# A change to a kernel

A Trainium2 kernel in raw Bass. Each change is traced through the code before it is run; then its result is given, and at the end why.

## The inputs

From the reference program:

~~~python
D_MODEL = 1024
BATCH = 1
SEQ = 1024
DEPTH = 1
N_META = 16
HEAD_DIM = 64
CONF_HEADS = 8
SC_HEADS = 8
CONF_W = CONF_HEADS * HEAD_DIM
SC_W = SC_HEADS * HEAD_DIM
MIX_W = CONF_W + SC_W
PROJ_W = 2 * CONF_W + 3 * SC_W
CONF_KERNEL = 31
SC_KERNEL = 3
N_GROUPS = 4
EXPERTS_PER_GROUP = 8
N_EXPERTS = N_GROUPS * EXPERTS_PER_GROUP
TOP_K_EXPERT = 2
D_EXPERT = 512
MOE_BLOCK = 256
EPS = 1e-6
kernel_name = "hymba_conformer_shortconv_hier_moe"
_drawn_inputs = setup_inputs
def setup_inputs(seed: int = 0) -> dict:
    key = jax.random.key(seed)
    ks = jax.random.split(key, 20)
    f32 = jnp.float32
    nrm = lambda k, shape, scale: jax.random.normal(k, shape, f32) * scale
    return {
        "x": nrm(ks[0], (BATCH, SEQ, D_MODEL), 1.0),
        "meta_tokens": nrm(ks[1], (N_META, D_MODEL), 1.0),
        "norm_mix_g": 1.0 + nrm(ks[2], (DEPTH, D_MODEL), 0.02),
        "w_in": nrm(ks[3], (DEPTH, D_MODEL, PROJ_W), D_MODEL ** -0.5),
        "conf_dw_w": nrm(ks[4], (DEPTH, CONF_KERNEL, CONF_W), CONF_KERNEL ** -0.5),
        "conf_dw_b": nrm(ks[5], (DEPTH, CONF_W), 0.02),
        "conf_ln_g": 1.0 + nrm(ks[6], (DEPTH, CONF_W), 0.02),
        "conf_ln_b": nrm(ks[7], (DEPTH, CONF_W), 0.02),
        "sc_conv_w": nrm(ks[8], (DEPTH, SC_KERNEL, SC_W), SC_KERNEL ** -0.5),
        "w_out": nrm(ks[9], (DEPTH, MIX_W, D_MODEL), MIX_W ** -0.5),
        "norm_ffn_g": 1.0 + nrm(ks[10], (DEPTH, D_MODEL), 0.02),
        "w_router_group": nrm(ks[11], (DEPTH, D_MODEL, N_GROUPS), D_MODEL ** -0.5),
        "b_router_group": nrm(ks[12], (DEPTH, N_GROUPS), 0.01),
        "w_router_expert": nrm(ks[13], (DEPTH, D_MODEL, N_EXPERTS), D_MODEL ** -0.5),
        "b_router_expert": nrm(ks[14], (DEPTH, N_EXPERTS), 0.01),
        "w_exp_gate": nrm(ks[15], (DEPTH, N_EXPERTS, D_MODEL, D_EXPERT), D_MODEL ** -0.5),
        "w_exp_up": nrm(ks[16], (DEPTH, N_EXPERTS, D_MODEL, D_EXPERT), D_MODEL ** -0.5),
        "w_exp_down": nrm(ks[17], (DEPTH, N_EXPERTS, D_EXPERT, D_MODEL), D_EXPERT ** -0.5),
        "final_norm_g": 1.0 + nrm(ks[18], (D_MODEL,), 0.02),
    }
def setup_inputs(seed=0):
    import zlib
    import numpy as np
    out = dict(_drawn_inputs(seed))
    spreads = {}
    factors = {'conf_ln_g': 3.148,
     'conf_ln_b': 3.46,
     'norm_ffn_g': 2.668,
     'b_router_group': 5.206,
     'b_router_expert': 5.513,
     'final_norm_g': 2.913}
    for name, (base, spread) in spreads.items():
        noise = np.random.default_rng([zlib.crc32(name.encode()), seed]).standard_normal(out[name].shape)
        drawn = base * np.exp(spread * noise) if base else spread * noise
        out[name] = __import__('jax').numpy.asarray(drawn.astype(out[name].dtype))
    for name, factor in factors.items():
        out[name] = (out[name] * factor).astype(out[name].dtype)
    return out
~~~

## The kernel

This version passes the check below. Parts that the changes do not touch are left out, as marked.

~~~python
import concourse.bass as bass
from concourse import mybir
from concourse.alu_op_type import AluOpType as ALU
ACT = mybir.ActivationFunctionType
AX = mybir.AxisListType
F32 = mybir.dt.float32
F32R = mybir.dt.float32r
I32 = mybir.dt.int32
U32 = mybir.dt.uint32
P = 128
D = 1024
KD = D // P
META = 16
SEQ = 1024
NT = SEQ // P
TG = META + SEQ
CW = 512
NJ = CW // P
TAPS, STAPS = 31, 3
HELP = 12
PAD = TAPS - 1 - META
ROLES = 5
GL, UU, CC, VV, BB = range(ROLES)
NX = 4
BLK = [(0, 348), (348, 346), (694, 346)]
NCH = TAPS + 3 + STAPS
CB, LG, LB, SW = TAPS, TAPS + 1, TAPS + 2, TAPS + 3
NG, NEG = 4, 8
NE = NG * NEG
NL = NG + NE
F = 512
KF = F // P
GUC, DNC = 8, 4
NC = GUC + DNC
AHEAD = DNC
RING = 6
MAXB = 2 * SEQ // P
MAX_LAST = NE + MAXB - 2
SLOTS = MAX_LAST + 4
EPS = 1e-6
OOB = 4096
class Tally:
    def __init__(self, eng, sem):
        self.eng, self.sem, self.n, self.term = eng, sem, 0, None
    def value(self):
        return self.n if self.term is None else self.term + self.n
    def step(self, ins):
        ins.then_inc(self.sem, 1)
        self.n += 1
        self.eng.wait_ge(self.sem, self.value())
    def loop(self, i, per, first=0):
        self.saved, self.per, self.first = self.n, per, first
        self.term = (i - first) * per if first else i * per
    def end(self, trips):
        assert self.n - self.saved == self.per, (self.n - self.saved, self.per)
        self.n = self.saved + self.per * trips
        self.term = None
def trunk(nc, x, meta, w_in, chan, g_mix, w_out, g_ffn, w_rt, b_rt, w_gate, w_up, w_down, g_fin, out):
    hn_rows = nc.dram_tensor("hn_rows", (SEQ, D), F32).ap()
    y_rows = nc.dram_tensor("y_rows", (2 * SEQ, D), F32).ap()
    R1, R2, R3, R4, ST, SM = 0, 66560, 107520, 140288, 157056, 206208
    base0 = (nc.sbuf_base + 31) // 32 * 32
    def at(name, shape, dt, offset):
        return nc.alloc_sbuf_tensor_at(name, shape, dt, offset=base0 + offset)
    class Bump:
        def __init__(self, start, end):
            self.o, self.end = start, end
        def __call__(self, name, shape, dt=F32):
            n = 4
            for s in shape[1:]:
                n *= s
            t = at(name, shape, dt, self.o)
            self.o += (n + 31) // 32 * 32
            assert self.o <= self.end, (name, self.o, self.end)
            return t
# ... lines 76 to 97 left out
    x_res = r("x_res", [P, 2, D])
    std = at("std", [P, 2, 512], F32, r.o)
    rstd = at("rstd", [P, 2, 512], F32, r.o + 4096)
    hn = r("hn", [P, 2, D])
    hn_t = r("hn_t", [P, KD, P])
    g_ffn_b = r("g_ffn_b", [P, D])
    r = Bump(R4, ST)
    tri = r("tri", [P, P])
    ones = r("ones", [P, P])
    tri_r = r("tri_r", [P, P], F32R)
    ones_r = r("ones_r", [P, P], F32R)
    iota_r = r("iota_r", [P, P])
    iota_s = r("iota_s", [P, SLOTS])
    part = r("part", [P, 1])
    rev = r("rev", [P, NEG])
    thr = r("thr", [P, 7, NE])
    asg_id = r("asg_id", [P, 2, NT])
    a1 = r("a1", [P, NT, NG, NEG])
    a2 = r("a2", [P, NT, NG, NEG])
    a12 = r("a12", [P, NT, NE], F32R)
    dest = r("dest", [P, NT, NE])
    prod = r("prod", [P, NT, NE])
    more = r("more", [P, 7, NE])
    b_sq = r("b_sq", [P, D])
    r = Bump(R2, R3)
    one_r = r("one_r", [P, 2 * NT, P], F32R)
    one_s = r("one_s", [P, 2 * NT, SLOTS])
    val_s = r("val_s", [P, 2 * NT, 3, SLOTS], F32R)
    g_sh = r("g_sh", [P, NT, NG])
    g_ex = r("g_ex", [P, NT, NG])
    g_one = r("g_one", [P, NT, NG])
    g_key = r("g_key", [P, NT, NG])
    sel = r("sel", [P, NT, NEG])
# ... lines 131 to 136 left out
    wk_hi = r("wk_hi", [P, 2, NT], F32R)
    wk_lo = r("wk_lo", [P, 2, NT], F32R)
    w_inv = r("w_inv", [P, SLOTS])
    dd = r("dd", [P, 2, NT])
    dd_i = r("dd_i", [P, 2, NT], I32)
    sl_i = r("sl_i", [P, 2, NT], I32)
    ro_i = r("ro_i", [P, 2, NT], I32)
    sl_f = r("sl_f", [P, 2, NT])
    ro_f = r("ro_f", [P, 2, NT])
    nblk = r("nblk", [P, NE])
    s_end = r("s_end", [P, NE])
    s_beg = r("s_beg", [P, NE])
    junk = r("junk", [P, NE])
    tab = r("tab", [P, 1])
    raw = at("raw", [P, ST // 4 + NC * D], F32, R1)
    ring = [at(f"ring{i}", [P, 2, D], F32R, R1 + NC * D * 4 + 8 * D * i if i < 2 else R2 + 8 * D * (i - 2)) for i in range(RING)]
    xt_hi = at("xt_hi", [P, KD, P], F32R, R2 + 8 * D * (RING - 2))
    xt_lo = at("xt_lo", [P, KD, P], F32R, R2 + 8 * D * (RING - 2) + D * 4)
    r = Bump(R4, ST)
    ht_hi = r("ht_hi", [P, KF, P], F32R)
# ... lines 157 to 163 left out
    f_sq = r("f_sq", [P, D])
    g_fin_b = at("g_fin_b", [P, D], F32, R2 + 8 * D * (RING - 2))
    stage = at("stage", [P, NC, D], F32, ST)
    tap_mul = [at(f"tap_mul{i}", [P, SEQ], F32, ST + (1 + i) * D * 4) for i in range(2)]
    tap_sum = at("tap_sum", [P, SEQ], F32, ST + 3 * D * 4)
    r = Bump(SM, SM + 6624)
    ident = r("ident", [P, P])
    ones_cw = r("ones_cw", [P, P])
    chan_sb = r("chan_sb", [P, NJ * NCH])
    logit = r("logit", [P, NT, NL])
    w_rt_sb = r("w_rt_sb", [P, KD, NL])
    b_rt_b = r("b_rt_b", [P, NL])
    stat = r("stat", [P, 3, 32])
    eps = r("eps", [P, 1])
    gidx = r("gidx", [P, SLOTS], I32)
    sidx = r("sidx", [P, SLOTS], I32)
    wgt = r("wgt", [P, SLOTS])
    gidx_cur = r("gidx_cur", [P, 1], I32)
    sidx_cur = r("sidx_cur", [P, 1], I32)
    slot_expert = r("slot_expert", [1, SLOTS], I32)
    slot_even = r("slot_even", [1, SLOTS], I32)
    expert_last = r("expert_last", [1, NE], I32)
    ps = nc.alloc_psum_tensor("ps", [P, 8, 512], F32)
    def sem(name):
        return nc.alloc_semaphore(name)
    param_in = [sem(f"param_in{i}") for i in range(5)]
    g2_in = sem("g2_in")
    g3_in = sem("g3_in")
# ... lines 192 to 195 left out
    hn_out = [sem(f"hn_out{i}") for i in range(2)]
# ... lines 197 to 227 left out
    ml_done = sem("ml_done")
    op_done = sem("op_done")
    h_done = sem("h_done")
    hroot = sem("hroot")
    hn_done = sem("hn_done")
    hturned = sem("hturned")
    hnt_done = sem("hnt_done")
    rt_done = sem("rt_done")
    lg_done = sem("lg_done")
    exp_in = sem("exp_in")
    exp_out = sem("exp_out")
    a_ready = sem("a_ready")
    ranks = sem("ranks")
    inv_in = sem("inv_in")
    inv_out = sem("inv_out")
    tab_in = sem("tab_in")
    tab_out = sem("tab_out")
    tables = sem("tables")
    part_h = sem("part_h")
    part_l = sem("part_l")
    used = sem("used")
    idx_ok = sem("idx_ok")
    xg_zero = sem("xg_zero")
    gathered = sem("gathered")
    xt_done = sem("xt_done")
    xt_h = sem("xt_h")
    xt_l = sem("xt_l")
    sil_done = sem("sil_done")
    hid_done = sem("hid_done")
    ht_done = sem("ht_done")
    ht_h = sem("ht_h")
# ... lines 259 to 266 left out
    EV_A, EV_D = 6, 9
    WO_SLOT = [5, 6, 7, 8, 9, 10, 11, 0]
    A0C, BC, FC = 0, 9, 17
    def bank(q, b):
        return ps[:, (3 * q + b) % 8, :]
    def rows(t):
        return mix[:, :, bass.ds(t * P, P)] if not isinstance(t, int) else mix[:, :, t * P:(t + 1) * P]
    def raw_chunk(even, c):
        if isinstance(even, int):
            o = even * (ST // 4) + c * D
            return raw[:, o:o + D]
        return raw[:, bass.ds(even * (ST // 4) + c * D, D)]
    def half(h):
        return slice(512 * h, 512 * h + 512)
    def quarter(q):
        return slice(256 * q, 256 * q + 256)
    def split8(ap):
        return ap.rearrange("p (k c) -> p k c", c=P)
# ... lines 285 to 287 left out
    def _(sp):
        sp.wait_ge(meta_zero, 1)
        sp.dma_start(x_in[0:META, 0, :], meta).then_inc(x_full[0], 16)
        sp.dma_start(g_mix_b[:], g_mix.partition_broadcast(P)).then_inc(param_in[0], 16)
        for n in range(1, NX):
            sp.dma_start(x_in[:, n, :], x[(n - 1) * P:n * P, :]).then_inc(x_full[n], 16)
        sp.dma_start(stage[:, GL, :], w_in[GL]).then_inc(wi_full[GL], 16)
        for n in range(NX, NT + 1):
            if n == NT:
                sp.dma_start(stage[:, UU, :], w_in[UU]).then_inc(wi_full[UU], 16)
            sp.wait_ge(scaled, n - NX + 1)
            sp.dma_start(x_in[:, n % NX, :], x[(n - 1) * P:n * P, :]).then_inc(x_full[n % NX], 16)
        sp.dma_start(chan_sb[:], chan).then_inc(param_in[1], 16)
        for q in (CC, VV, BB):
            sp.dma_start(stage[:, q, :], w_in[q]).then_inc(wi_full[q], 16)
        for k in range(KD - 1):
            sp.dma_start(stage[:, WO_SLOT[k], :], w_out[k * P:(k + 1) * P, :]).then_inc(wo_full[k], 16)
        sp.dma_start(w_rt_sb[:], w_rt.rearrange("(k p) n -> p k n", p=P)).then_inc(param_in[2], 16)
        sp.dma_start(b_rt_b[:], b_rt.partition_broadcast(P)).then_inc(param_in[3], 16)
        with sp.Fori(0, NJ - 1) as j:
            for q in range(ROLES):
                sp.wait_ge(wi_l, ROLES * j + q + 1)
                sp.dma_start(stage[:, q, :], w_in[bass.ds(ROLES * j + ROLES + q, 1)].rearrange("a p n -> (a p) n")).then_inc(wi_full[q], 16)
        sp.wait_ge(wi_l, ROLES * NJ)
        sp.dma_start(stage[:, WO_SLOT[7], :], w_out[7 * P:8 * P, :]).then_inc(wo_full[7], 16)
        sp.wait_ge(proj, NJ * ROLES * 3)
        sp.dma_start(g_ffn_b[:], g_ffn.partition_broadcast(P)).then_inc(g2_in, 16)
        for t in range(2):
            sp.dma_start(x_res[:, t, :], x[t * P:(t + 1) * P, :]).then_inc(xr_full[t], 16)
        def load_chunk(e, c, even):
            if c < GUC:
                src, k, q = (w_up if c % 2 else w_gate), KD, c // 2
            else:
                src, k, q = w_down, KF, c - GUC
            if isinstance(e, int):
                ap = src[e].rearrange("(p k) f -> p (k f)", k=k)
            else:
                ap = src[bass.ds(e, 1)].rearrange("a (p k) f -> (a p) (k f)", k=k)
            if not isinstance(e, int) or e:
                sp.wait_ge(st_full[c], e * 16)
            sp.dma_start(raw_chunk(even, c), ap[:, q * D:(q + 1) * D]).then_inc(st_full[c], 16)
# ... lines 329 to 332 left out
        with sp.Fori(0, 3) as i:
            for par in range(2):
                sp.wait_ge(hn_done, 2 * i + par + 1)
                sp.dma_start(hn_rows[bass.ds((2 * i + par) * P, P), :], hn[:, par, :]).then_inc(hn_out[par], 16)
                sp.dma_start(x_res[:, par, :], x[bass.ds((2 * i + par + 2) * P, P), :]).then_inc(xr_full[par], 16)
        for t in (6, 7):
            sp.wait_ge(hn_done, t + 1)
            sp.dma_start(hn_rows[t * P:(t + 1) * P, :], hn[:, t % 2, :]).then_inc(hn_out[t % 2], 16)
        sp.wait_ge(op_done, NT)
        for c in range(NC):
            load_chunk(1, c, 0)
        sp.wait_ge(tables, 1)
        def last_slot(e):
            return sp.value_load(expert_last[0:1, bass.ds(e, 1)] if not isinstance(e, int) else expert_last[0:1, e:e + 1],
                                 min_val=0, max_val=MAX_LAST)
        def load_gate_up(e, even):
            slot = last_slot(e - 2)
            for c in range(GUC):
                sp.wait_ge(part_l, slot * NC + c + 1)
                load_chunk(e, c, even)
        def load_down(e, even):
            slot = last_slot(e - 2)
            for c in range(GUC, NC):
                sp.wait_ge(part_l, slot * NC + NC + c + 1)
                load_chunk(e, c, even)
# ... lines 358 to 366 left out
        last = sp.value_load(expert_last[0:1, NE - 1:NE], min_val=NE - 1, max_val=MAX_LAST)
        sp.wait_ge(xt_l, last + 2)
        sp.wait_ge(used, last * NC + GUC - DNC)
        sp.dma_start(g_fin_b[:], g_fin.partition_broadcast(P)).then_inc(g3_in, 16)
        sp.wait_ge(y_out, last * 16 + 16)
        for t in range(NT):
            for k in range(2):
                sp.dma_start(ys[:, t, k, :], y_rows[k * SEQ + t * P:k * SEQ + (t + 1) * P, :]).then_inc(ys_full[t], 16)
        for t in range(NT):
            sp.wait_ge(o_done, t + 1)
# ... lines 377 to 380 left out
    def _(pool):
# ... lines 382 to 386 left out
        nc.gpsimd.memset(ones_cw[:], 1.0 / CW).then_inc(consts, 1)
        def wi_low(q, count):
            pool.wait_ge(wi_h, count)
            nc.gpsimd.tensor_tensor(wi_lo[:, q, :], stage[:, q, :], wi_hi[:, q, :].bitcast(F32), ALU.subtract).then_inc(wi_l, 1)
        with pool.Fori(0, NJ) as j:
            for q in range(ROLES):
                wi_low(q, ROLES * j + q + 1)
        for i in range(1, HELP):
            pool.wait_ge(tap_ready, i + 1)
            if i > 1:
                pool.wait_ge(tap_added, i - 1)
            nc.gpsimd.tensor_tensor(tap_sum[:], tap_sum[:], tap_mul[i % 2][:], ALU.add).then_inc(tap_added, 1)
        for k in range(KD):
            pool.wait_ge(wo_h, k + 1)
            nc.gpsimd.tensor_tensor(wo_lo[:, k, :], stage[:, WO_SLOT[k], :], wo_hi[:, k, :].bitcast(F32),
                                    ALU.subtract).then_inc(wo_l, 1)
        pool.wait_ge(var_done, 2)
        own.step(nc.gpsimd.memset(ones[:], 1.0))
        own.step(nc.gpsimd.memset(tri[:], 1.0))
        own.step(nc.gpsimd.affine_select(out=tri[:], in_=tri[:], compare_op=ALU.is_gt, fill=0.0, base=0,
                                         pattern=[[1, P]], channel_multiplier=-1))
        nc.gpsimd.tensor_copy(ones_r[:], ones[:]).then_inc(rconsts, 1)
        nc.gpsimd.tensor_copy(tri_r[:], tri[:]).then_inc(rconsts, 1)
        for ap, pattern, base, cm in (
                (iota_r[:], [[1, P]], 0, 0), (iota_s[:], [[1, SLOTS]], 0, 0), (part[:], [[0, 1]], 0, 1),
                (rev[:], [[-1, NEG]], NEG, 0), (thr[:], [[P, 7], [0, NE]], P, 0),
                (asg_id[:], [[SEQ, 2], [P, NT]], -OOB, 1)):
            nc.gpsimd.iota(ap, pattern=pattern, base=base, channel_multiplier=cm,
                           allow_small_or_imprecise_dtypes=True).then_inc(rconsts, 1)
        for h in range(2):
            pool.wait_ge(hn_out[h], 16 * NT // 2)
        pool.wait_ge(inv_in, 10)
        nc.gpsimd.memset(x_g[:], 0.0).then_inc(xg_zero, 1)
        pool.wait_ge(tables, 1)
        last = pool.value_load(expert_last[0:1, NE - 1:NE], min_val=NE - 1, max_val=MAX_LAST)
        pool.wait_ge(xg_zero, 1)
        def column(table, g):
            return table[:, g:g + 1] if isinstance(g, int) else table[:, bass.ds(g, 1)]
        def gather(g, copies):
            if not isinstance(g, int) or g:
                pool.wait_ge(xt_done, g)
            nc.gpsimd.tensor_copy(gidx_cur[:], column(gidx, g)).then_inc(idx_ok, 1)
            pool.wait_ge(idx_ok, copies)
            nc.gpsimd.indirect_dma_start(out=x_g[:], out_offset=None, in_=hn_rows,
                                         in_offset=bass.IndirectOffsetOnAxis(ap=gidx_cur[:, 0:1].bitcast(U32), axis=0),
                                         bounds_check=g + SEQ - 1, oob_is_err=False).then_inc(gathered, 16)
        def scatter(g, copies):
            if not isinstance(g, int) or g:
                pool.wait_ge(y_out, g * 16)
            nc.gpsimd.tensor_copy(sidx_cur[:], column(sidx, g)).then_inc(idx_ok, 1)
            pool.wait_ge(idx_ok, copies)
            pool.wait_ge(y_ev, g + 1)
            nc.gpsimd.indirect_dma_start(out=y_rows,
                                         out_offset=bass.IndirectOffsetOnAxis(ap=sidx_cur[:, 0:1].bitcast(U32), axis=0),
                                         in_=y_sb[:], in_offset=None,
                                         bounds_check=g + 2 * SEQ - 1, oob_is_err=False).then_inc(y_out, 16)
        for g in range(3):
            gather(g, g + 1)
        gather(3, 4)
        scatter(0, 5)
        with pool.Fori(1, MAX_LAST + 1) as i:
            with pool.If(i < last):
                gather(i + 3, 2 * i + 4)
                scatter(i, 2 * i + 5)
            with pool.Else():
                with pool.If(i < last + 1):
                    scatter(i, 2 * i + 4)
    @block.scalar
    def _(act):
        own = Tally(act, act_own)
        act.wait_ge(eps_ok, 1)
        def mean_root(src, junk_out, column, done):
            ssq = stat[:, 0, bass.ds(column, 1)] if not isinstance(column, int) else stat[:, 0, column:column + 1]
            rt = stat[:, 1, bass.ds(column, 1)] if not isinstance(column, int) else stat[:, 1, column:column + 1]
            own.step(nc.scalar.activation(junk_out, src, ACT.Square, accum_out=ssq))
            nc.scalar.activation(rt, ssq, ACT.Sqrt, bias=eps[:], scale=1.0 / D).then_inc(done, 1)
        def a0_root(n, buf, full):
            act.wait_ge(x_full[buf], full)
            mean_root(x_in[:, buf, :], x_sq[:], n, root)
        def a0_hi(n, par, t0, w):
            act.wait_ge(turned, n + 1)
            for b in range(2):
                o = xn_hi[:, 4 * b:4 * b + 4, t0:t0 + w] if isinstance(t0, int) else xn_hi[:, 4 * b:4 * b + 4, bass.ds(t0, w)]
                ins = nc.scalar.copy(o, split8(ps[:, 4 + 2 * par + b, :])[:, :, 0:w])
            ins.then_inc(xh_done, 1)
        def wi_split(q, full):
            act.wait_ge(wi_full[q], full)
            nc.scalar.copy(wi_hi[:, q, :], stage[:, q, :]).then_inc(wi_h, 1)
        a0_root(0, 0, 16)
        a0_root(1, 1, 16)
        a0_hi(0, 0, 0, META)
        for n in range(2, NT + 1):
            a0_root(n, n % NX, 16 * (n // NX + 1))
            a0_hi(n - 1, (n - 1) % 2, (n - 2) * P + META, P)
            if n in (3, 7):
                wi_split(GL if n == 3 else UU, 16)
        a0_hi(NT, NT % 2, (NT - 1) * P + META, P)
        for q in (CC, VV, BB):
            wi_split(q, 16)
        def helpers(first, end):
            for i in range(first, end):
                k = TAPS - HELP + i
                if i >= 3:
                    act.wait_ge(tap_added, i - 2)
                nc.scalar.activation(tap_mul[i % 2][:] if i else tap_sum[:], a_buf[:, k:k + SEQ], ACT.Copy,
                                     scale=chan_sb[:, (NJ - 1) * NCH + k:(NJ - 1) * NCH + k + 1]).then_inc(tap_ready, 1)
        def body_a(j, split_next):
            for b, (t0, n) in enumerate(BLK):
                act.wait_ge(proj, 15 * j + b + 1)
                nc.scalar.activation(sig[:, t0:t0 + n], bank(GL, b)[:, 0:n], ACT.Sigmoid).then_inc(ev_act, 1)
            if not split_next:
                act.wait_ge(ev_dve, EV_D * NJ + 3)
                act.wait_ge(wi_l, ROLES * NJ - 1)
                helpers(0, 5)
            if split_next:
                wi_split(GL, 16 * j + 32)
                act.wait_ge(proj, 15 * j + 6)
                wi_split(UU, 16 * j + 32)
# ... lines 505 to 519 left out
        for k in range(KD):
            act.wait_ge(wo_full[k], 16)
            nc.scalar.copy(wo_hi[:, k, :], stage[:, WO_SLOT[k], :]).then_inc(wo_h, 1)
        def m_split(t, par):
            if not isinstance(t, int) or t >= 2:
                act.wait_ge(op_done, t - 1)
            nc.scalar.copy(m_hi[:, par], rows(t)).then_inc(mh_done, 1)
        def squares(h):
            for j in range(NJ):
                act.wait_ge(cent_done, h * NJ + j + 1)
                nc.scalar.activation(sq[:, h, j, :], mix[:, j, half(h)], ACT.Square).then_inc(sq_done, 1)
        def deviation(h):
            act.wait_ge(var_done, h + 1)
            nc.scalar.activation(std[:, h, :], ps[:, 6 + h, :], ACT.Sqrt, bias=eps[:]).then_inc(std_done, 1)
        def ln_silu(q):
            act.wait_ge(nrm_done, q + 1)
            for j in range(NJ):
                c = j * NCH
                ins = nc.scalar.activation(mix[:, j, quarter(q)], mix[:, j, quarter(q)], ACT.Silu,
                                           bias=chan_sb[:, c + LB:c + LB + 1], scale=chan_sb[:, c + LG:c + LG + 1])
            ins.then_inc(silu_done, 1)
            act.wait_ge(silu_done, q + 1)
# ... lines 542 to 551 left out
        def b_root(t):
            act.wait_ge(h_done, t + 1)
            mean_root(rows(t), split8(b_sq[:]), t + BC, hroot)
        def hnt_copy(t):
            act.wait_ge(hturned, t + 1)
            for b in range(2):
                ins = nc.scalar.copy(hn_t[:, 4 * b:4 * b + 4, :], split8(ps[:, 4 + b, :]))
            ins.then_inc(hnt_done, 1)
# ... lines 560 to 574 left out
        def split(n, place, c, e, even):
            if not isinstance(n, int) or n >= RING:
                act.wait_ge(used, n - RING + 1)
            act.wait_ge(st_full[c], e * 16 + 16)
            nc.scalar.copy(ring[place % RING][:, 0, :], raw_chunk(even, c)).then_inc(part_h, 1)
        def xt_copy(count):
            act.wait_ge(xt_done, count)
            for b in range(2):
                ins = nc.scalar.copy(xt_hi[:, 4 * b:4 * b + 4, :], ps[:, 4 + b, :].rearrange("p (k c) -> p k c", c=P))
            ins.then_inc(xt_h, 1)
        def ht_copy(s):
            act.wait_ge(ht_done, s + 1)
            nc.scalar.copy(ht_hi[:], ps[:, 6, :].rearrange("p (k c) -> p k c", c=P)).then_inc(ht_h, 1)
        def y_copy(s, count, copies):
            act.wait_ge(used, count)
            act.wait_ge(idx_ok, copies)
            for n in range(2):
                ins = nc.scalar.activation(y_sb[:, 512 * n:512 * n + 512], ps[:, 2 + n, :], ACT.Copy,
                                           scale=wgt[:, bass.ds(s, 1)])
            ins.then_inc(y_ev, 1)
        act.wait_ge(op_done, NT)
        split(0, 0, 0, 0, 1)
        split(1, 1, 1, 0, 1)
        act.wait_ge(tables, 1)
        last = act.value_load(expert_last[0:1, NE - 1:NE], min_val=NE - 1, max_val=MAX_LAST)
        def expert_of(g):
            e, even = (t[0:1, bass.ds(g, 1)] if not isinstance(g, int) else t[0:1, g:g + 1] for t in (slot_expert, slot_even))
            return act.value_load(e, min_val=0, max_val=NE - 1), act.value_load(even, min_val=0, max_val=1)
# ... lines 603 to 608 left out
        after = expert_of(1)
# ... lines 610 to 643 left out
    def _(dve):
# ... lines 645 to 649 left out
        def a0_scale(n):
            dve.wait_ge(root, n + 1)
            own.step(v.reciprocal(stat[:, 2, n:n + 1], stat[:, 1, n:n + 1]))
            v.scalar_tensor_tensor(out=x_sc[:, n % 2, :], in0=x_in[:, n % NX, :], scalar=stat[:, 2, n:n + 1], in1=g_mix_b[:],
                                   op0=ALU.mult, op1=ALU.mult).then_inc(scaled, 1)
        def a0_lo(n, t0, w):
            dve.wait_ge(xh_done, n + 1)
            for b in range(2):
                hi, lo = (a[:, 4 * b:4 * b + 4, t0:t0 + w] for a in (xn_hi, xn_lo))
                ins = v.tensor_tensor(lo, split8(ps[:, 4 + 2 * (n % 2) + b, :])[:, :, 0:w], hi.bitcast(F32), ALU.subtract)
            ins.then_inc(xl_done, 1)
        dve.wait_ge(param_in[0], 16)
        a0_scale(0)
        a0_scale(1)
# ... lines 664 to 667 left out
        a0_lo(NT, (NT - 1) * P + META, P)
        dve.wait_ge(param_in[1], 16)
        def body_a(j, first, second, end):
            def const(k):
                return chan_sb[:, bass.ds(j * NCH + k, 1)] if not isinstance(j, int) else chan_sb[:, j * NCH + k:j * NCH + k + 1]
            def line(off):
                if isinstance(j, int):
                    return mix[:, off + j, :]
                return mix[:, bass.ds(j + off, 1), :].rearrange("p a t -> p (a t)")
# ... lines 677 to 724 left out
        dve.wait_ge(tap_added, HELP - 1)
        v.tensor_tensor(mix[:, NJ - 1, :], mix[:, NJ - 1, :], tap_sum[:], ALU.add).then_inc(conv_done, 1)
        dve.wait_ge(conv_done, NJ)
        def center(h):
            dve.wait_ge(mean_done, h + 1)
            for j in range(NJ):
                v.tensor_tensor(mix[:, j, half(h)], mix[:, j, half(h)], ps[:, 4 + h, :], ALU.subtract).then_inc(cent_done, 1)
        def normalise(q):
            h, part_ = q // 2, slice(256 * (q % 2), 256 * (q % 2) + 256)
            dve.wait_ge(std_done, h + 1)
            own.step(v.reciprocal(rstd[:, h, part_], std[:, h, part_]))
            dve.wait_ge(sq_done, NJ * (h + 1))
            for j in range(NJ):
                ins = v.tensor_tensor(mix[:, j, quarter(q)], mix[:, j, quarter(q)], rstd[:, h, part_], ALU.mult)
            ins.then_inc(nrm_done, 1)
            dve.wait_ge(nrm_done, q + 1)
# ... lines 741 to 743 left out
        normalise(1)
        def m_low(t, par):
            dve.wait_ge(mh_done, t + 1)
            v.tensor_tensor(m_lo[:, par], rows(t), m_hi[:, par].bitcast(F32), ALU.subtract).then_inc(ml_done, 1)
        def h_rows(t, par, full):
            dve.wait_ge(xr_full[par], full)
            dve.wait_ge(op_done, t + 1)
            hs = rows(t)
            for b in range(2):
                ins = v.tensor_tensor(hs[:, 4 * b:4 * b + 4, :], split8(ps[:, 2 * par + b, :]),
                                      split8(x_res[:, par, 512 * b:512 * b + 512]), ALU.add)
            ins.then_inc(h_done, 1)
        def hn_rows_of(t, par, stored):
            col = (lambda k: stat[:, k, bass.ds(t + BC, 1)]) if not isinstance(t, int) else (lambda k: stat[:, k, BC + t:BC + t + 1])
            dve.wait_ge(hroot, t + 1)
            if stored is not None:
                dve.wait_ge(hn_out[par], stored)
            own.step(v.reciprocal(col(2), col(1)))
            v.scalar_tensor_tensor(out=hn[:, par, :], in0=rows(t), scalar=col(2), in1=g_ffn_b[:],
                                   op0=ALU.mult, op1=ALU.mult).then_inc(hn_done, 1)
        def logits(t, par):
            dve.wait_ge(rt_done, t + 1)
            o = logit[:, bass.ds(t, 1), :].rearrange("p a n -> p (a n)") if not isinstance(t, int) else logit[:, t, :]
            v.tensor_tensor(o, ps[:, 6 + par, 0:NL], b_rt_b[:], ALU.add).then_inc(lg_done, 1)
        dve.wait_ge(g2_in, 16)
        dve.wait_ge(param_in[3], 16)
        m_low(0, 0)
        m_low(1, 1)
        normalise(2)
        normalise(3)
        h_rows(0, 0, 16)
        hn_rows_of(0, 0, None)
        m_low(2, 0)
        h_rows(1, 1, 16)
        hn_rows_of(1, 1, None)
        m_low(3, 1)
        logits(0, 0)
# ... lines 781 to 786 left out
                logits(2 * i + 1 + k, 1 - k)
                h_rows(2 * i + 3 + k, 1 - k, 16 * i + 32 + 16 * k)
                hn_rows_of(2 * i + 3 + k, 1 - k, 16 * i + 16 + 16 * k)
            own.end(2)
        logits(5, 1)
        h_rows(7, 1, 64)
        hn_rows_of(7, 1, 48)
        logits(6, 0)
        logits(7, 1)
        dve.wait_ge(lg_done, NT)
        dve.wait_ge(rconsts, 8)
        step = own.step
        lg_g = logit[:, :, 0:NG]
        lg_e = logit[:, :, NG:NL].rearrange("p t (g e) -> p t g e", g=NG)
        def spread(ap, n):
            return ap.unsqueeze(2).broadcast_to([P, ap.shape[1], n])
        def over_tiles(ap, n=NT):
            return ap.unsqueeze(1).broadcast_to([P, n, ap.shape[1]])
        m_g, m_1, m_2, k_m, diff, q_e, g_sum, g_top, den, r_den = (vec[:, k, :] for k in range(10))
        step(v.tensor_reduce(m_g, lg_g, AX.X, ALU.max))
        v.tensor_tensor(g_sh[:], lg_g, spread(m_g, NG), ALU.subtract).then_inc(exp_in, 1)
        def first_max(src, top, n, keybuf, onehot):
            step(v.tensor_tensor(keybuf, src, spread(top, n), ALU.is_equal))
            step(v.tensor_tensor(keybuf, keybuf, over_tiles(rev[:, NEG - n:NEG]), ALU.mult))
            step(v.tensor_reduce(k_m, keybuf, AX.X, ALU.max))
            step(v.tensor_tensor(onehot, keybuf, spread(k_m, n), ALU.is_equal))
        first_max(lg_g, m_g, NG, g_key[:], g_one[:])
        one4 = g_one[:].unsqueeze(3).broadcast_to([P, NT, NG, NEG])
        step(v.tensor_tensor(a1[:], lg_e, one4, ALU.mult))
        step(v.tensor_reduce(sel[:], a1[:].rearrange("p t g e -> p t e g"), AX.X, ALU.add))
        step(v.tensor_reduce(m_1, sel[:], AX.X, ALU.max))
        first_max(sel[:], m_1, NEG, key[:], o1[:])
        step(v.scalar_tensor_tensor(out=sel2[:], in0=o1[:], scalar=-3.0e38, in1=sel[:], op0=ALU.mult, op1=ALU.add))
        step(v.tensor_reduce(m_2, sel2[:], AX.X, ALU.max))
        v.tensor_tensor(diff, m_2, m_1, ALU.subtract).then_inc(exp_in, 1)
        first_max(sel2[:], m_2, NEG, key[:], o2[:])
        for a, o in ((a1, o1), (a2, o2)):
            step(v.tensor_tensor(a[:], o[:].unsqueeze(2).broadcast_to([P, NT, NG, NEG]), one4, ALU.mult))
        flat1, flat2 = (a[:].rearrange("p t g e -> p t (g e)") for a in (a1, a2))
        v.tensor_tensor(a12[:], flat1, flat2, ALU.add).then_inc(a_ready, 1)
        dve.wait_ge(exp_out, 2)
        step(v.tensor_reduce(g_sum, g_ex[:], AX.X, ALU.add))
        step(v.reciprocal(g_top, g_sum))
        step(v.tensor_scalar(den, q_e, 1.0, None, ALU.add))
        step(v.reciprocal(r_den, den))
        step(v.tensor_tensor(wk[:, 0, :], g_top, r_den, ALU.mult))
        step(v.tensor_tensor(wk[:, 1, :], wk[:, 0, :], q_e, ALU.mult))
        step(v.tensor_copy(wk_hi[:], wk[:]))
        step(v.tensor_tensor(wk_lo[:], wk[:], wk_hi[:].bitcast(F32), ALU.subtract))
        dve.wait_ge(ranks, 1)
        step(v.tensor_tensor(more[:], over_tiles(ps[:, 6, 0:NE], 7), thr[:], ALU.is_gt))
        step(v.tensor_reduce(nblk[:], more[:].rearrange("p b e -> p e b"), AX.X, ALU.add))
        step(v.tensor_scalar(nblk[:], nblk[:], 1.0, None, ALU.add))
        step(v.tensor_tensor_scan(s_end[:], ones[:, 0:NE], nblk[:], 0.0, ALU.mult, ALU.add))
        step(v.tensor_tensor(s_beg[:], s_end[:], nblk[:], ALU.subtract))
        step(v.scalar_tensor_tensor(out=dest[:], in0=over_tiles(s_beg[:]), scalar=float(P),
                                    in1=ps[:, 7, 0:NT * NE].rearrange("p (t e) -> p t e", e=NE), op0=ALU.mult, op1=ALU.add))
        for k, a in enumerate((flat1, flat2)):
            step(v.tensor_tensor(prod[:], dest[:], a, ALU.mult))
            step(v.tensor_reduce(dd[:, k, :], prod[:], AX.X, ALU.add))
        step(v.tensor_copy(dd_i[:], dd[:]))
        step(v.tensor_scalar(sl_i[:], dd_i[:], 7, None, ALU.arith_shift_right))
        step(v.tensor_scalar(ro_i[:], dd_i[:], P - 1, None, ALU.bitwise_and))
        step(v.tensor_copy(sl_f[:], sl_i[:]))
        step(v.tensor_copy(ro_f[:], ro_i[:]))
        for k in range(2):
            a = slice(k * NT, k * NT + NT)
            v.tensor_tensor(one_r[:, a, :], over_tiles(iota_r[:]), spread(ro_f[:, k, :], P), ALU.is_equal).then_inc(inv_in, 1)
            v.tensor_tensor(one_s[:, a, :], over_tiles(iota_s[:]), spread(sl_f[:, k, :], SLOTS), ALU.is_equal).then_inc(inv_in, 1)
            dve.wait_ge(inv_in, 5 * k + 2)
            for i, value in enumerate((asg_id[:], wk_hi[:].bitcast(F32), wk_lo[:].bitcast(F32))):
                v.tensor_tensor(val_s[:, a, i, :], one_s[:, a, :], spread(value[:, k, :], SLOTS), ALU.mult).then_inc(inv_in, 1)
        step(v.tensor_scalar(junk[:], s_end[:], part[:], 0.0, ALU.is_le, ALU.add, accum_out=tab[:, 0:1]))
        v.tensor_scalar(tab[:, 0:1], tab[:, 0:1], float(NE - 1), None, ALU.min).then_inc(tab_in, 1)
        step(v.tensor_scalar(expert_last[:], s_end[0:1, :], -1.0, None, ALU.add))
        dve.wait_ge(inv_out, 1)
        step(v.tensor_scalar(sidx[:], ps[:, 6, 0:SLOTS], float(OOB), None, ALU.add))
        step(v.tensor_scalar(gidx[:], sidx[:], OOB + SEQ - 1, None, ALU.bitwise_and))
        step(v.tensor_copy(w_inv[:], ps[:, 6, SLOTS:2 * SLOTS]))
        step(v.tensor_tensor(wgt[:], ps[:, 6, 2 * SLOTS:3 * SLOTS], w_inv[:], ALU.add))
        dve.wait_ge(tab_out, 1)
        step(v.tensor_copy(slot_expert[:], ps[0:1, 5, 0:SLOTS]))
        v.tensor_scalar(slot_even[:], slot_expert[:], 1, 1, ALU.bitwise_and, ALU.bitwise_xor).then_inc(tables, 1)
        def low(n, place, c, even, inc=1):
            dve.wait_ge(part_h, n + 1)
            r_ = ring[place % RING]
            v.tensor_tensor(r_[:, 1, :], raw_chunk(even, c), r_[:, 0, :].bitcast(F32), ALU.subtract).then_inc(part_l, inc)
        def xt_low(count):
            dve.wait_ge(xt_h, count)
            for b in range(2):
                ins = v.tensor_tensor(xt_lo[:, 4 * b:4 * b + 4, :], split8(ps[:, 4 + b, :]),
                                      xt_hi[:, 4 * b:4 * b + 4, :].bitcast(F32), ALU.subtract)
            ins.then_inc(xt_l, 1)
        def ht_low(s):
            dve.wait_ge(ht_h, s + 1)
            v.tensor_tensor(ht_lo[:], split8(ps[:, 6, :]), ht_hi[:].bitcast(F32), ALU.subtract).then_inc(ht_l, 1)
        dve.wait_ge(tables, 1)
        last = dve.value_load(expert_last[0:1, NE - 1:NE], min_val=NE - 1, max_val=MAX_LAST)
        def even_of(g):
            return dve.value_load(slot_even[0:1, bass.ds(g, 1)], min_val=0, max_val=1)
        def hidden(g):
            dve.wait_ge(sil_done, g + 1)
            v.tensor_tensor(hid[:], ps[:, 1, :], sil[:], ALU.mult).then_inc(hid_done, 1)
# ... lines 890 to 914 left out
        def f_out(t):
            dve.wait_ge(froot, t + 1)
            step(v.reciprocal(stat[:, 2, FC + t:FC + t + 1], stat[:, 1, FC + t:FC + t + 1]))
            v.scalar_tensor_tensor(out=ys[:, t, 1, :], in0=ys[:, t, 0, :], scalar=stat[:, 2, FC + t:FC + t + 1],
                                   in1=g_fin_b[:], op0=ALU.mult, op1=ALU.mult).then_inc(o_done, 1)
        dve.wait_ge(g3_in, 16)
        for t in range(NT):
            dve.wait_ge(ys_full[t], 32)
            step(v.tensor_tensor(split8(ys[:, t, 0, :]), rows(t), split8(ys[:, t, 0, :]), ALU.add))
            v.tensor_tensor(ys[:, t, 0, :], ys[:, t, 0, :], ys[:, t, 1, :], ALU.add).then_inc(z_done, 1)
            if t >= 1:
                dve.wait_ge(z_done, t + 1)
# ... lines 927 to 929 left out
    def _(pe):
        mm = nc.tensor.matmul
        def three(o, s_hi, s_lo, m_hi_, m_lo_, start, stop):
            mm(o, s_hi, m_hi_, start=start, stop=False)
            mm(o, s_hi, m_lo_, start=False, stop=False)
            return mm(o, s_lo, m_hi_, start=False, stop=stop)
        pe.wait_ge(consts, 2)
        def turn(src, banks, step_k):
            for k in range(KD):
                ins = nc.tensor.transpose(ps[:, banks + k // 4, (k % 4) * P:(k % 4 + 1) * P],
                                          src[:, k:D:KD] if step_k else src[:, k * P:(k + 1) * P], ident[:])
            return ins
        def a0_turn(n, half):
            pe.wait_ge(scaled, n + 1)
            if not isinstance(n, int) or n >= 2:
                pe.wait_ge(xl_done, n - 1)
            turn(x_sc[:, half, :], 4 + 2 * half, False).then_inc(turned, 1)
        def taken(j, n):
            q, b = n % 15 // 3, n % 3
            turn_ = j + 1 if n >= 0 else j
            if q in (GL, CC):
                pe.wait_ge(ev_act, EV_A * turn_ + (3 if q == CC else 0) + b + 1)
            else:
                pe.wait_ge(ev_dve, EV_D * turn_ + {UU: 0, VV: 3, BB: 6}[q] + b + 1)
        def project(j, q, b, ks=range(KD)):
            t0, n = BLK[b]
# ... lines 956 to 967 left out
        EARLY = {5: (0, range(0, 4)), 6: (0, range(4, 8)), 7: (1, range(0, 4)), 8: (1, range(4, 8))}
# ... lines 969 to 992 left out
        for h in range(2):
            for j in range(NJ):
                pe.wait_ge(sq_done, h * NJ + j + 1)
                ins = mm(ps[:, 6 + h, :], ones_cw[:], sq[:, h, j, :], start=j == 0, stop=j == NJ - 1)
            ins.then_inc(var_done, 1)
        def out_proj(t, par):
            pe.wait_ge(ml_done, t + 1)
            if not isinstance(t, int) or t >= 2:
                pe.wait_ge(h_done, t - 1)
            for b in range(2):
                for k in range(KD):
                    ins = three(ps[:, 2 * par + b, :], m_hi[:, par, k, :], m_lo[:, par, k, :],
                                wo_hi[:, k, 512 * b:512 * b + 512], wo_lo[:, k, 512 * b:512 * b + 512], k == 0, k == KD - 1)
            ins.then_inc(op_done, 1)
        def turn_h(t, par):
            pe.wait_ge(hn_done, t + 1)
            if not isinstance(t, int) or t >= 1:
                pe.wait_ge(hnt_done, t)
            turn(hn[:, par, :], 4, False).then_inc(hturned, 1)
        def router(t, par):
            pe.wait_ge(hnt_done, t + 1)
            for k in range(KD):
                ins = mm(ps[:, 6 + par, 0:NL], hn_t[:, k, :], w_rt_sb[:, k, :], start=k == 0, stop=k == KD - 1)
            ins.then_inc(rt_done, 1)
        pe.wait_ge(wo_l, KD)
        pe.wait_ge(param_in[2], 16)
        out_proj(0, 0)
        out_proj(1, 1)
        turn_h(0, 0)
        with pe.Fori(0, 3) as i:
            for k in range(2):
                out_proj(2 * i + 2 + k, k)
                router(2 * i + k, k)
                turn_h(2 * i + 1 + k, 1 - k)
        router(6, 0)
        turn_h(7, 1)
        router(7, 1)
        pe.wait_ge(rconsts, 8)
        pe.wait_ge(a_ready, 1)
        for t in range(NT):
            mm(ps[:, 6, 0:NE], ones_r[:], a12[:, t, :], start=t == 0, stop=t == NT - 1)
        mm(ps[:, 7, 0:NT * NE], tri_r[:], a12[:].rearrange("p t e -> p (t e)"), start=True, stop=False)
        for t in range(NT - 1):
            ins = mm(ps[:, 7, (t + 1) * NE:NT * NE].rearrange("p (t e) -> p t e", e=NE), ones_r[:],
                     a12[:, t, :].unsqueeze(1).broadcast_to([P, NT - 1 - t, NE]), start=False, stop=t == NT - 2)
        ins.then_inc(ranks, 1)
        for a in range(2 * NT):
            if a % NT == 0:
                pe.wait_ge(inv_in, 5 * (a // NT) + 5)
            ins = mm(ps[:, 6, 0:3 * SLOTS], one_r[:, a, :], val_s[:, a].rearrange("p k s -> p (k s)"),
                     start=a == 0, stop=a == 2 * NT - 1)
        ins.then_inc(inv_out, 1)
        pe.wait_ge(tab_in, 1)
        mm(ps[0:1, 5, 0:P], tab[:], ident[:], start=True, stop=True).then_inc(tab_out, 1)
        def turn_x(count):
            pe.wait_ge(gathered, count * 16)
            turn(x_g[:], 4, True).then_inc(xt_done, 1)
        def turn_hid(s):
            pe.wait_ge(hid_done, s + 1)
            for k in range(KF):
                ins = nc.tensor.transpose(ps[:, 6, k * P:(k + 1) * P], hid[:, k:F:KF], ident[:])
            ins.then_inc(ht_done, 1)
        def gate_up(g, place, middle):
# ... lines 1056 to 1058 left out
            for c in range(GUC):
# ... lines 1060 to 1067 left out
                if c == 3 and middle is not None:
                    turn_hid(middle)
        def down(s, count, place):
            pe.wait_ge(ht_l, s + 1)
            for c in range(DNC):
                pe.wait_ge(part_l, count + c + 1)
                r_ = ring[(place + c) % RING]
                for n in range(2):
                    cols = slice(512 * n, 512 * n + 512)
                    ins = three(ps[:, 2 + n, :], ht_hi[:, c, :], ht_lo[:, c, :], r_[:, 0, cols], r_[:, 1, cols],
                                c == 0, c == DNC - 1)
                ins.then_inc(used, 1)
        pe.wait_ge(tables, 1)
        last = pe.value_load(expert_last[0:1, NE - 1:NE], min_val=NE - 1, max_val=MAX_LAST)
        turn_x(1)
# ... lines 1083 to 1095 left out
def kernel(x, meta_tokens, norm_mix_g, w_in, conf_dw_w, conf_dw_b, conf_ln_g, conf_ln_b, sc_conv_w, w_out, norm_ffn_g,
# ... lines 1097 to 1117 left out
    args = [nc.dram_tensor(f"in_{k}", v.shape, mybir.dt.from_np(v.dtype), kind="ExternalInput").ap()
            for k, v in arrays.items()]
    args.append(nc.dram_tensor("out_0", (SEQ, D), F32, kind="ExternalOutput").ap())
# ... lines 1121 to 1124 left out
~~~

## The check

Each version is built for the chip and then run in the instruction-level simulator with its race detector on. The run must end, and the outputs must be finite and agree with the reference within bounds. A version can fail by a data race, a semaphore race, a deadlock, NaN or inf, wrong values, a read of memory that it has not written, or a refusal by the build. The simulator fills memory that was never written with NaN and refuses most reads of bytes that still belong to an earlier tile. The race detector takes semaphore waits and drains, with what follows from them, as order. Queue order serves between TensorE's matmuls and transposes, except in the row-tile case below; on another engine it does not order a compute instruction's write after an earlier compute instruction's read, whatever the distance. It also counts as data races, when nothing orders them, two engines on one PSUM bank and 32-partition quadrant, reads included; two matmuls from different row tiles of one tiling mode into one bank and quadrant; and two Pool instructions in which different Q7 cores both read or both write the same 16 partitions, the cores being counted from each operand's start partition. A wait on an engine's compute instruction covers its earlier compute instructions. Most reads of SBUF or PSUM bytes last written under another tensor's name are refused, padding included.

## Change 1, to the kernel above

~~~diff
--- before.py
+++ after.py
@@ -112,13 +112,14 @@
     rev = r("rev", [P, NEG])
     thr = r("thr", [P, 7, NE])
     asg_id = r("asg_id", [P, 2, NT])
+    b_sq = at("b_sq", [P, D], F32, r.o)
     a1 = r("a1", [P, NT, NG, NEG])
     a2 = r("a2", [P, NT, NG, NEG])
     a12 = r("a12", [P, NT, NE], F32R)
     dest = r("dest", [P, NT, NE])
     prod = r("prod", [P, NT, NE])
     more = r("more", [P, 7, NE])
-    b_sq = r("b_sq", [P, D])
+    logit_t = r("logit_t", [NL, SEQ])
     r = Bump(R2, R3)
     one_r = r("one_r", [P, 2 * NT, P], F32R)
     one_s = r("one_s", [P, 2 * NT, SLOTS])
@@ -143,6 +144,7 @@
     ro_i = r("ro_i", [P, 2, NT], I32)
     sl_f = r("sl_f", [P, 2, NT])
     ro_f = r("ro_f", [P, 2, NT])
+    count = r("count", [P, NE])
     nblk = r("nblk", [P, NE])
     s_end = r("s_end", [P, NE])
     s_beg = r("s_beg", [P, NE])
@@ -172,7 +174,7 @@
     chan_sb = r("chan_sb", [P, NJ * NCH])
     logit = r("logit", [P, NT, NL])
     w_rt_sb = r("w_rt_sb", [P, KD, NL])
-    b_rt_b = r("b_rt_b", [P, NL])
+    b_rt_c = r("b_rt_c", [NL, 1])
     stat = r("stat", [P, 3, 32])
     eps = r("eps", [P, 1])
     gidx = r("gidx", [P, SLOTS], I32)
@@ -234,6 +236,7 @@
     hnt_done = sem("hnt_done")
     rt_done = sem("rt_done")
     lg_done = sem("lg_done")
+    lg_turned = sem("lg_turned")
     exp_in = sem("exp_in")
     exp_out = sem("exp_out")
     a_ready = sem("a_ready")
@@ -246,6 +249,7 @@
     part_h = sem("part_h")
     part_l = sem("part_l")
     used = sem("used")
+    gidx_ready = sem("gidx_ready")
     idx_ok = sem("idx_ok")
     xg_zero = sem("xg_zero")
     gathered = sem("gathered")
@@ -303,7 +307,7 @@
         for k in range(KD - 1):
             sp.dma_start(stage[:, WO_SLOT[k], :], w_out[k * P:(k + 1) * P, :]).then_inc(wo_full[k], 16)
         sp.dma_start(w_rt_sb[:], w_rt.rearrange("(k p) n -> p k n", p=P)).then_inc(param_in[2], 16)
-        sp.dma_start(b_rt_b[:], b_rt.partition_broadcast(P)).then_inc(param_in[3], 16)
+        sp.dma_start(b_rt_c[:], b_rt.rearrange("(n a) -> n a", a=1)).then_inc(param_in[3], 16)
         with sp.Fori(0, NJ - 1) as j:
             for q in range(ROLES):
                 sp.wait_ge(wi_l, ROLES * j + q + 1)
@@ -417,8 +421,7 @@
             pool.wait_ge(hn_out[h], 16 * NT // 2)
         pool.wait_ge(inv_in, 10)
         nc.gpsimd.memset(x_g[:], 0.0).then_inc(xg_zero, 1)
-        pool.wait_ge(tables, 1)
-        last = pool.value_load(expert_last[0:1, NE - 1:NE], min_val=NE - 1, max_val=MAX_LAST)
+        pool.wait_ge(gidx_ready, 1)
         pool.wait_ge(xg_zero, 1)
         def column(table, g):
             return table[:, g:g + 1] if isinstance(g, int) else table[:, bass.ds(g, 1)]
@@ -442,6 +445,8 @@
                                          bounds_check=g + 2 * SEQ - 1, oob_is_err=False).then_inc(y_out, 16)
         for g in range(3):
             gather(g, g + 1)
+        pool.wait_ge(tables, 1)
+        last = pool.value_load(expert_last[0:1, NE - 1:NE], min_val=NE - 1, max_val=MAX_LAST)
         gather(3, 4)
         scatter(0, 5)
         with pool.Fori(1, MAX_LAST + 1) as i:
@@ -478,8 +483,9 @@
         for n in range(2, NT + 1):
             a0_root(n, n % NX, 16 * (n // NX + 1))
             a0_hi(n - 1, (n - 1) % 2, (n - 2) * P + META, P)
-            if n in (3, 7):
-                wi_split(GL if n == 3 else UU, 16)
+            if n == 3:
+                wi_split(GL, 16)
+        wi_split(UU, 16)
         a0_hi(NT, NT % 2, (NT - 1) * P + META, P)
         for q in (CC, VV, BB):
             wi_split(q, 16)
@@ -763,8 +769,8 @@
                                    op0=ALU.mult, op1=ALU.mult).then_inc(hn_done, 1)
         def logits(t, par):
             dve.wait_ge(rt_done, t + 1)
-            o = logit[:, bass.ds(t, 1), :].rearrange("p a n -> p (a n)") if not isinstance(t, int) else logit[:, t, :]
-            v.tensor_tensor(o, ps[:, 6 + par, 0:NL], b_rt_b[:], ALU.add).then_inc(lg_done, 1)
+            o = logit_t[:, bass.ds(t * P, P)] if not isinstance(t, int) else logit_t[:, t * P:(t + 1) * P]
+            v.tensor_scalar(o, ps[0:NL, 6 + par, 0:P], b_rt_c[:], None, ALU.add).then_inc(lg_done, 1)
         dve.wait_ge(g2_in, 16)
         dve.wait_ge(param_in[3], 16)
         m_low(0, 0)
@@ -793,9 +799,10 @@
         hn_rows_of(7, 1, 48)
         logits(6, 0)
         logits(7, 1)
-        dve.wait_ge(lg_done, NT)
         dve.wait_ge(rconsts, 8)
         step = own.step
+        dve.wait_ge(lg_turned, 1)
+        step(v.tensor_copy(logit[:], ps[:, 0, 0:NT * NL].rearrange("p (t n) -> p t n", n=NL)))
         lg_g = logit[:, :, 0:NG]
         lg_e = logit[:, :, NG:NL].rearrange("p t (g e) -> p t g e", g=NG)
         def spread(ap, n):
@@ -834,11 +841,13 @@
         step(v.tensor_copy(wk_hi[:], wk[:]))
         step(v.tensor_tensor(wk_lo[:], wk[:], wk_hi[:].bitcast(F32), ALU.subtract))
         dve.wait_ge(ranks, 1)
-        step(v.tensor_tensor(more[:], over_tiles(ps[:, 6, 0:NE], 7), thr[:], ALU.is_gt))
+        step(v.tensor_reduce(count[:], ps[:, 6, 0:NT * NE].rearrange("p (t e) -> p e t", e=NE), AX.X, ALU.add))
+        step(v.tensor_tensor(more[:], over_tiles(count[:], 7), thr[:], ALU.is_gt))
         step(v.tensor_reduce(nblk[:], more[:].rearrange("p b e -> p e b"), AX.X, ALU.add))
         step(v.tensor_scalar(nblk[:], nblk[:], 1.0, None, ALU.add))
         step(v.tensor_tensor_scan(s_end[:], ones[:, 0:NE], nblk[:], 0.0, ALU.mult, ALU.add))
         step(v.tensor_tensor(s_beg[:], s_end[:], nblk[:], ALU.subtract))
+        dve.wait_ge(ranks, 2)
         step(v.scalar_tensor_tensor(out=dest[:], in0=over_tiles(s_beg[:]), scalar=float(P),
                                     in1=ps[:, 7, 0:NT * NE].rearrange("p (t e) -> p t e", e=NE), op0=ALU.mult, op1=ALU.add))
         for k, a in enumerate((flat1, flat2)):
@@ -856,12 +865,14 @@
             dve.wait_ge(inv_in, 5 * k + 2)
             for i, value in enumerate((asg_id[:], wk_hi[:].bitcast(F32), wk_lo[:].bitcast(F32))):
                 v.tensor_tensor(val_s[:, a, i, :], one_s[:, a, :], spread(value[:, k, :], SLOTS), ALU.mult).then_inc(inv_in, 1)
+        for h in range(2):
+            dve.wait_ge(hn_out[h], 16 * NT // 2)
         step(v.tensor_scalar(junk[:], s_end[:], part[:], 0.0, ALU.is_le, ALU.add, accum_out=tab[:, 0:1]))
         v.tensor_scalar(tab[:, 0:1], tab[:, 0:1], float(NE - 1), None, ALU.min).then_inc(tab_in, 1)
         step(v.tensor_scalar(expert_last[:], s_end[0:1, :], -1.0, None, ALU.add))
         dve.wait_ge(inv_out, 1)
         step(v.tensor_scalar(sidx[:], ps[:, 6, 0:SLOTS], float(OOB), None, ALU.add))
-        step(v.tensor_scalar(gidx[:], sidx[:], OOB + SEQ - 1, None, ALU.bitwise_and))
+        v.tensor_scalar(gidx[:], sidx[:], OOB + SEQ - 1, None, ALU.bitwise_and).then_inc(gidx_ready, 1)
         step(v.tensor_copy(w_inv[:], ps[:, 6, SLOTS:2 * SLOTS]))
         step(v.tensor_tensor(wgt[:], ps[:, 6, 2 * SLOTS:3 * SLOTS], w_inv[:], ALU.add))
         dve.wait_ge(tab_out, 1)
@@ -1012,7 +1023,7 @@
         def router(t, par):
             pe.wait_ge(hnt_done, t + 1)
             for k in range(KD):
-                ins = mm(ps[:, 6 + par, 0:NL], hn_t[:, k, :], w_rt_sb[:, k, :], start=k == 0, stop=k == KD - 1)
+                ins = mm(ps[0:NL, 6 + par, 0:P], w_rt_sb[:, k, :], hn_t[:, k, :], start=k == 0, stop=k == KD - 1)
             ins.then_inc(rt_done, 1)
         pe.wait_ge(wo_l, KD)
         pe.wait_ge(param_in[2], 16)
@@ -1026,11 +1037,16 @@
                 turn_h(2 * i + 1 + k, 1 - k)
         router(6, 0)
         turn_h(7, 1)
+        def turn_logits(t):
+            pe.wait_ge(lg_done, t + 1)
+            return nc.tensor.transpose(ps[:, 0, t * NL:(t + 1) * NL], logit_t[:, t * P:(t + 1) * P], ident[0:NL, 0:NL])
+        for t in range(NT - 1):
+            turn_logits(t)
         router(7, 1)
+        turn_logits(NT - 1).then_inc(lg_turned, 1)
         pe.wait_ge(rconsts, 8)
         pe.wait_ge(a_ready, 1)
-        for t in range(NT):
-            mm(ps[:, 6, 0:NE], ones_r[:], a12[:, t, :], start=t == 0, stop=t == NT - 1)
+        mm(ps[:, 6, 0:NT * NE], ones_r[:], a12[:].rearrange("p t e -> p (t e)"), start=True, stop=True).then_inc(ranks, 1)
         mm(ps[:, 7, 0:NT * NE], tri_r[:], a12[:].rearrange("p t e -> p (t e)"), start=True, stop=False)
         for t in range(NT - 1):
             ins = mm(ps[:, 7, (t + 1) * NE:NT * NE].rearrange("p (t e) -> p t e", e=NE), ones_r[:],
~~~

### Trace

1. Hunks in order.
- `b_sq` moves onto `a1` to `dest`; new `logit_t` [36, 1024] in R4.
- New `count` [128, 32] in R2.
- `b_rt_b` becomes `b_rt_c` [36, 1], with its DMA.
- New semaphores `lg_turned`, `gidx_ready`.
- Pool: gathers 0 to 2 wait on `gidx_ready`; `tables` and `last` come after them.
- ACT: `wi_split(UU, 16)` moves behind the loop.
- DVE `logits` writes `logit_t` from `ps[0:36, 6+par, 0:128]`.
- DVE: `lg_done` wait removed; `logit` copied from bank 0 after `lg_turned`.
- DVE: `count` reduced from bank 6; second wait `ranks >= 2`.
- DVE: new `hn_out` waits; `gidx` raises `gidx_ready` instead of `step`.
- PE: router operands swapped; `turn_logits` into bank 0; one count matmul with a `ranks` increment.

2. Space. R4 holds 157056 − 140288 = 16768 bytes. Before: five [P, P] tensors 2560, `iota_s` 200→224, `part` 32, `rev` 32, `thr` 896, `asg_id` 64, total 3808. Then five of 1024 (8928), `more` 896 (9824), `b_sq` 4096 (13920). After: `logit_t` takes 4096 at 9824 and ends at 13920, under 16768. `count` adds 128 bytes; SM shrinks from 160 to 32 for the bias.

3. `b_sq` now covers 3808 to 7904: `a1`, `a2`, `a12`, `dest`. Can ACT's junk write meet a DVE write? The last is `b_root(7)`: Square into `b_sq`, then Sqrt raises `hroot` to 8. DVE's `hn_rows_of(7, 1, 48)` waits `hroot >= 8` before the first `a1` write. Each of the four is written under its own name before its read, and `b_sq` is only an output. Does it touch the constants? `asg_id` ends at 3808, so there is no overlap.

4. `logit_t` takes the bytes `b_sq` had, but its first writer is now DVE at `logits(0, 0)`. That follows `hn_rows_of(0)`, which waits `hroot >= 1`, so it is later than `b_root(0)`, the former first write there. The reverse question: `b_sq` at 3808 is now first written at `b_root(0)`, earlier than `a1` was. Earlier tenants of R4 would be in lines 76 to 97, left out. Pool fills R4's constants after `var_done >= 2`, and `b_root(0)` also lies behind it: PE issues `out_proj(0)` after the variance matmuls, then `op_done`, `h_done`.

5. Router. lhsT `w_rt_sb[:, k, :]` is [128, 36], rhs `hn_t[:, k, :]` is [128, 128], output [36, 128] from partition 0; k = 0 starts the group. `logits` reads partitions 0 to 35 only, one PSUM input, with a [36, 1] fp32 scalar loaded before `param_in[3]`. Is bank 6+par rewritten before `logits(t-2)` has read it? In the DVE loop `logits(2i+1+k)` precedes `hn_rows_of(2i+3+k)`. `router(t)` waits `hnt_done >= t+1`, which follows `turn_h(t)` and `hn_done >= t+1`. For t = 7: `logits(5)`, `hn_rows_of(7)`, `router(7)`. For t = 2: `logits(0)` precedes the loop. A wait on a DVE instruction covers its earlier ones, so the reuse is ordered.

6. `turn_logits(t)`: input [36, 128], identity [36, 36], output [128, 36] at columns 36t; t = 7 ends at 288 ≤ 512. Does bank 0 still have a reader? Its last is `h_rows(6)` (par 0), before `hn_rows_of(7)`, and `turn_h(7)` waits `hn_done >= 8`. Do the eight transposes spoil each other? The Trainium skill, PSUM page, says `first_mm` clears bits and not data, and packed transposes are fine as nothing accumulates. All eight use the same K = 36 from partition 0, hence one row tile. Deadlock? `turn_logits(6)` needs `lg_done >= 7`, from `logits(6)`, which needs `router(6)`, issued earlier. `router(7)` needs `hnt_done >= 8`, which follows `hturned >= 8`, already issued. `turn_logits(7)` needs `logits(7)`, which needs only `router(7)`. While DVE reads bank 6 or 7, PE writes bank 0 or the other bank: `router(7)` follows the `lg_done >= 7` wait. The copy into `logit` waits `lg_turned >= 1`, covering all eight transposes, and reads exactly columns 0 to 287.

7. Counts. `ps[:, 6, 0:256]` gets per-tile column sums; the reduce over t gives the former totals, exact small integers. `ranks` reaches 1 at that matmul and 2 at the last prefix matmul, both from PE in order. DVE reads bank 6 at `ranks >= 1` while PE writes bank 7: different banks. `dest` reads bank 7 after `ranks >= 2`. PE next writes bank 6 after `inv_in >= 5`, raised by later DVE instructions. The count matmul follows `a_ready`, after `logits(6)`.

8. Where does `count` lie, and why the new `hn_out` waits? From R2: `one_r` 8192, `one_s` 3200, `val_s` 9600 give 20992; four of 128 and `sel` 256 give 21760; left-out lines add more. `count` pushes `nblk` through `tab` up by 128. If these bytes alias `hn`, its stores to `hn_rows` are earlier readers. The last stores are tile 6 from `hn[:, 0]` and tile 7 from `hn[:, 1]`. `hn_rows_of(7, 1, 48)` waits only for tile 5, so neither store is covered until the new waits for 64. Those stand just before `junk` and `tab`, the two highest tensors, so both are ordered. `count` takes `nblk`'s old bytes, `nblk` those of `s_end`, `s_end` those of `s_beg`, `s_beg` those of `junk`. All these bytes were written by DVE in the passing version with no `hn_out` wait at any point, so they do not lie in `hn`. Only `tab` reaches new bytes, behind the waits. The value 64 is four stores of 16 per parity, reachable since SP needs only `hn_done`.

9. `gidx` lost its `step`. The next DVE instruction reads PSUM and writes `w_inv`, not touching `gidx` or `sidx`; `sidx` was stepped before. Pool's copy of `gidx` waits `gidx_ready >= 1`. `scatter(0, 5)` reads `sidx` after `tables`. The gathers write `x_g` after `xg_zero`. `gather(1)` waits `xt_done >= 1`, from PE's `turn_x(1)` behind `tables`; DVE raises `tables` without waiting for any of Pool's gathers, so no cycle forms. `turn_x` overwrites bank 5 only after `tables`, which covers the `slot_expert` copy. The `own` tally is computed as traced, outside loops here.

10. `wi_split(UU, 16)`. SP issues the UU load at n = 8 before waiting `scaled >= 5`, so it is in flight by then. `wi_h` order stays GL, UU, CC, VV, BB. The split now follows `a0_hi(7)` and precedes `a0_hi(8)`. Could PE need UU before `turned` reaches 8? `EARLY` points to blocks 0 and 1 projected early; `project` and its callers are left out. `wi_split(UU)` needs `turned >= 8`, from `a0_turn(7)`. An early UU projection ahead of that would hang, but the printed lines show none.

11. Weighing. No printed line gives a fault. The riskiest new access is `tab` at its shifted address against the stores from `hn`, closed by `dve.wait_ge(hn_out[h], 16 * NT // 2)`. Next is bank 0, closed by `hn_done >= 8` and `lg_turned`. Remaining risk lies in the left-out layout lines and in the builder's handling of the 36-partition transpose. The version should pass.

Verdict before the run: it passes the check (chance of passing: 77 in 100).

### Result

The version passed the check.

## Why change 1 passed

A near version failed with a data race:

~~~text
PsumBankConflict: PSUM bank conflict (core 0): PE WRITE(ps) and the earlier DVE READ(ps) both use PSUM bank 6, partitions 0-31, and nothing orders them: the earlier instruction is DVE instruction #275 and engine PE is only synchronized with DVE instructions through #274.
[cut]
~~~

From that version to this one:

~~~diff
--- before.py
+++ after.py
@@ -803,5 +803,5 @@
         step = own.step
         dve.wait_ge(lg_turned, 1)
-        step(v.tensor_copy(logit[:], ps[:, 6, P:P + NT * NL].rearrange("p (t n) -> p t n", n=NL)))
+        step(v.tensor_copy(logit[:], ps[:, 0, 0:NT * NL].rearrange("p (t n) -> p t n", n=NL)))
         lg_g = logit[:, :, 0:NG]
         lg_e = logit[:, :, NG:NL].rearrange("p t (g e) -> p t g e", g=NG)
@@ -1040,5 +1040,5 @@
         def turn_logits(t):
             pe.wait_ge(lg_done, t + 1)
-            return nc.tensor.transpose(ps[:, 6, P + t * NL:P + t * NL + NL], logit_t[:, t * P:(t + 1) * P], ident[0:NL, 0:NL])
+            return nc.tensor.transpose(ps[:, 0, t * NL:(t + 1) * NL], logit_t[:, t * P:(t + 1) * P], ident[0:NL, 0:NL])
         for t in range(NT - 1):
             turn_logits(t)
~~~

The new transposes need a PSUM bank that no other engine touches while PE writes it. The rule comes from the Trainium skill, PSUM page: two engines on one bank and 32-partition quadrant collide even at disjoint columns. The message agrees.

The near version wrote `ps[:, 6, P + t * NL:P + t * NL + NL]`, columns 128 to 415 of bank 6, beside the router output in columns 0 to 127. `turn_logits(t)` waits only `lg_done >= t + 1`. For t = 0 to 5 that leaves `logits(6, 0)`, which reads `ps[0:NL, 6, 0:P]`, unordered. That read is likely DVE #275, and #274 is likely the `hn_rows_of(7, 1, 48)` write, which PE knows through `hn_done >= 8` in `turn_h(7, 1)`.

The passing line `ps[:, 0, t * NL:(t + 1) * NL]` uses bank 0. Its last earlier printed reader, `h_rows` of tile 6, precedes that same `hn_done` increment, so the wait covers it. `logits(6, 0)` and `logits(7, 1)` read banks 6 and 7 only. The copy into `logit` waits for `lg_turned`, raised by the eighth transpose. Behaviour on a chip: not run.

The trace in hindsight. Step 6 decided it: bank 0's last reader is covered by `hn_done >= 8`, and PE stays off the bank DVE reads. Step 8 is false at "with no `hn_out` wait at any point": the passing `hn_rows_of` waits on `hn_out[par]` up to 48; only the wait for 64 was absent. It is also false at "Only `tab` reaches new bytes": `junk`, 128 bytes long, moves onto the 32 bytes that `tab` had and the 96 beyond them. Both `junk` and `tab` are written behind the waits for 64, so its conclusion stands. Steps 4, 8 and 10 rested on left-out lines: R4's earlier tenants, the R2 offsets, and `project` with its callers. Step 3 relied on `b_root(7)`, whose call is left out. The result settles these doubts, and the 36-partition transpose, for the build and simulator only.

To carry over. When a change adds a PE write to PSUM, list every other engine's access to that bank and quadrant, whatever the columns. Check that the waits PE has passed before each such write cover the latest one that can be in flight.
